# A change to a kernel

A Trainium2 kernel in raw Bass. Each change is traced through the code before it is run; then its result is given, and at the end why.

## The inputs

From the reference program:

~~~python
D_MODEL = 1024
BATCH = 1
SEQ = 256
DEPTH = 2
CTX_LEN = 256
GRID_W = 64
W_A = D_MODEL // 4
A_GROUPS = 4
A_CHUNK = 128
W_B = D_MODEL // 4
CONV_W = 3
HEAD_DIM = 64
W_C = D_MODEL // 2
N_HEADS = W_C // HEAD_DIM
N_KV = 2
WINDOW = 128
BLOCK = 128
MIX_WIDTH = W_A + W_B + W_C
ROPE_BASE = 10000.0
QUARTER = HEAD_DIM // 4
ATTN_SCALE = HEAD_DIM ** -0.5
EPS = 1e-6
SPLITS = (W_A, 2 * W_A, 2 * W_A + W_B, 2 * W_A + 2 * W_B, 2 * W_A + 3 * W_B,
          2 * W_A + 3 * W_B + W_C, 2 * W_A + 3 * W_B + W_C + N_KV * HEAD_DIM)
KV_START = 2 * W_A + 3 * W_B + W_C
IN_COLS = KV_START + 2 * N_KV * HEAD_DIM
N_EXPERTS = 16
N_GROUPS = 4
EXPERTS_PER_GROUP = N_EXPERTS // N_GROUPS
TOP_K = 2
D_EXPERT = 512
kernel_name = "hybrid_parallel_mixer_diffusion_trunk"
_drawn_inputs = setup_inputs
def setup_inputs(seed: int = 0) -> dict:
    key = jax.random.key(seed)
    ks = jax.random.split(key, 24)
    f32 = jnp.float32
    def nrm(k, shape, s):
        return jax.random.normal(k, shape, f32) * s
    return {
        "x": nrm(ks[0], (BATCH, SEQ, D_MODEL), 1.0),
        "c": nrm(ks[1], (BATCH, D_MODEL), 1.0),
        "ctx": nrm(ks[2], (BATCH, CTX_LEN, D_MODEL), 1.0),
        "c_ctx": nrm(ks[3], (D_MODEL,), 1.0),
        "w_mod": nrm(ks[4], (DEPTH, D_MODEL, 6 * D_MODEL), 0.5 * D_MODEL ** -0.5),
        "b_mod": nrm(ks[5], (DEPTH, 6 * D_MODEL), 0.02),
        "norm1_g": 1.0 + nrm(ks[6], (DEPTH, D_MODEL), 0.02),
        "norm2_g": 1.0 + nrm(ks[7], (DEPTH, D_MODEL), 0.02),
        "w_in": nrm(ks[8], (DEPTH, D_MODEL, IN_COLS), D_MODEL ** -0.5),
        "gmlp_g": 1.0 + nrm(ks[9], (DEPTH, W_A), 0.02),
        "w_s": nrm(ks[10], (DEPTH, A_GROUPS, A_CHUNK, A_CHUNK), A_CHUNK ** -0.5),
        "b_s": nrm(ks[11], (DEPTH, A_GROUPS, A_CHUNK), 0.02),
        "conv_w": nrm(ks[12], (DEPTH, CONV_W, W_B), CONV_W ** -0.5),
        "attn_sink": nrm(ks[13], (DEPTH, N_HEADS), 0.5),
        "w_out": nrm(ks[14], (DEPTH, MIX_WIDTH, D_MODEL), MIX_WIDTH ** -0.5),
        "router_w": nrm(ks[15], (D_MODEL, N_EXPERTS), D_MODEL ** -0.5),
        "router_b": nrm(ks[16], (N_EXPERTS,), 0.01),
        "w_gate": nrm(ks[17], (DEPTH, N_EXPERTS, D_MODEL, D_EXPERT), D_MODEL ** -0.5),
        "w_up": nrm(ks[18], (DEPTH, N_EXPERTS, D_MODEL, D_EXPERT), D_MODEL ** -0.5),
        "w_down": nrm(ks[19], (DEPTH, N_EXPERTS, D_EXPERT, D_MODEL), D_EXPERT ** -0.5),
        "final_g": 1.0 + nrm(ks[20], (D_MODEL,), 0.02),
    }
def setup_inputs(seed=0):
    import zlib
    import numpy as np
    out = dict(_drawn_inputs(seed))
    spreads = {}
    factors = {'gmlp_g': 6.049, 'b_s': 8.0, 'attn_sink': 21.756, 'final_g': 8.779}
    for name, (base, spread) in spreads.items():
        noise = np.random.default_rng([zlib.crc32(name.encode()), seed]).standard_normal(out[name].shape)
        drawn = base * np.exp(spread * noise) if base else spread * noise
        out[name] = __import__('jax').numpy.asarray(drawn.astype(out[name].dtype))
    for name, factor in factors.items():
        out[name] = (out[name] * factor).astype(out[name].dtype)
    return out
~~~

## The kernel

This version passes the check below. Parts that the changes do not touch are left out, as marked.

~~~python
from contextlib import ExitStack
import numpy as np
import concourse.bass as bass
from concourse import mybir
F32 = mybir.dt.float32
I32 = mybir.dt.int32
U32 = mybir.dt.uint32
ALU = mybir.AluOpType
ACT = mybir.ActivationFunctionType
AX = mybir.AxisListType.X
P = 128
MB = 1 << 20
# ... lines 13 to 15 left out
SLOTS = 32
# ... lines 17 to 23 stand in the diff
    tok = np.arange(2 * P, dtype=np.float32)
    inv = (ROPE_BASE ** (-np.arange(quarter, dtype=np.float32) / quarter)).astype(np.float32)
# ... lines 26 to 28 left out
    sin2 = np.stack([-sin, sin], axis=2).reshape(2, P, head_dim)
    i, j = np.arange(P)[:, None], np.arange(P)[None, :]
# ... lines 31 to 37 stand in the diff
    i, j = np.arange(P)[:, None], np.arange(P)[None, :]
    before = (np.arange(n_experts)[None, :] < np.arange(n_experts + 1)[:, None]).reshape(1, -1)
    return np.concatenate([i < j, np.ones((P, P)), np.tile(before, (P, 1))], axis=1).astype(np.float32)
class Stage:
    def __init__(self, sem, total):
        self.sem, self.total = sem, total
    def at(self, layer, n):
        return layer * self.total + n
# ... lines 46 to 56 left out
        self.eng, self.sem, self.n = eng, sem, 0
# ... lines 58 to 61 left out
    def link(self, ins):
        self.eng.wait_ge(self.sem, self.inc(ins))
def hybrid_trunk(nc, x, c, ctx, c_ctx, w_mod, b_mod, norm1_g, norm2_g, w_in, gmlp_g, w_s, b_s,
                 conv_w, attn_sink, w_out, router_w, router_b, w_gate, w_up, w_down, final_g,
                 consts, rconsts, out):
    DEPTH, D, _ = w_mod.shape
    KD = D // P
    W_A = gmlp_g.shape[1]
    A_GROUPS = w_s.shape[1]
    NH = attn_sink.shape[1]
    HD = 64
    NKV = 2
    W_C = NH * HD
# ... lines 75 to 81 left out
    NE = w_gate.shape[1]
    FE = w_gate.shape[3]
    KF = FE // P
    NX, NALL = 2, 4
    MODW = 6 * D
    NTILE = 2 * NALL * P // SLOTS + 2 * NE + 4
    AHEAD = P // SLOTS
    Q = D // AHEAD
    NP = 6 * DEPTH
    HK = KD // 2
    MH = D // 2
# ... lines 93 to 98 stand in the diff
            return es.enter_context(nc.sbuf_tensor(name, shape, dt))
        def sem(name):
            return es.enter_context(nc.semaphore(name))
        def lsem(name):
            return [sem(f"{name}_{l}") for l in range(DEPTH)]
        mod_d = nc.dram_tensor("mod_rows", [DEPTH, 2, MODW], F32).ap()
        hsort = nc.dram_tensor("h_by_expert", [NTILE * SLOTS, D], F32).ap()
        ysort = nc.dram_tensor("y_by_expert", [NTILE * SLOTS, D], F32).ap()
        SLOT = 2 * KD * FE + KF * D
        big = sb("weight_ring", [P, RING * SLOT])
        xres = sb("residual", [P, NALL, D])
        ybuf = sb("conv_y", [P, D])
        vbuf = sb("gmlp_v", [P, D])
        qkbuf = sb("qk_tokens", [P, NALL * (W_C + 256) + NALL * P])
        qtbuf = sb("q_k_transposed", [P, 4096])
        cst = sb("consts_sb", [P, N_CONST])
        mrow = sb("modulation_sums", [P, MH])
        esum = sb("sink_minus_max", [P, NH])
        wst = sb("w_s_transposed", [P, A_GROUPS, P])
        bsb = sb("b_s_rows", [P, 2, P])
        rwb = sb("router_w_sb", [P, KD, NE])
        mt = sb("layer_columns", [P, 32])
# ... lines 121 to 124 left out
        sinkb = sb("sink_rows", [P, NH])
        nsink = sb("minus_sink", [P, NH])
        rbb = sb("router_b_rows", [P, NE])
        st = sb("row_stats", [P, 6, NALL + 1])
# ... lines 129 to 133 left out
        posf = sb("slot_numbers_f", [P, 2, NALL])
        posi = sb("slot_numbers", [P, 2, NALL], I32)
        wtk = sb("gate_weights", [P, 2, NALL])
        tab = [mrow[0:1, 32 * l:32 * l + 32].bitcast(I32) for l in range(DEPTH)]
# ... lines 138 to 166 left out
        def hr(l, i):
            return work(l, 10240 + 1024 * i, 1024)
# ... lines 169 to 190 left out
        rows = qtbuf[:, 0:P]
# ... lines 192 to 194 left out
        h2 = qtbuf[:, :].rearrange("p (t n) -> p t n", t=NALL)
        hrow = [qkbuf[:, (4 + i) * Q:(5 + i) * Q] for i in range(2)]
        hTe = qkbuf[:, 6 * Q:7 * Q]
        sg = qkbuf[2 * SLOTS:P, 7 * Q:8 * Q]
        ae = qkbuf[0:2 * SLOTS, 7 * Q:8 * Q]
        ysb = [qkbuf[:, (8 + i) * Q:(9 + i) * Q] for i in range(2)]
# ... lines 201 to 210 stand in the diff
        s_x = [sem('s_x'), sem('s_ctx')]
# ... lines 212 to 218 left out
        s_modt, s_modtc = sem("s_modturned"), sem("s_modturned_copied")
# ... lines 220 to 229 stand in the diff
        s_tA = Stage(sem("s_tA"), 4)
# ... lines 231 to 238 left out
        s_kz = Stage(sem("s_kz"), 1)
# ... lines 240 to 243 left out
        s_vn = Stage(sem("s_vn"), 4)
# ... lines 245 to 251 stand in the diff
        s_es = Stage(sem("s_expsink"), 4)
# ... lines 253 to 268 left out
        s_h2V = Stage(sem("s_h2TV"), 4)
# ... lines 270 to 282 stand in the diff
        s_scat = Stage(sem("s_scatter"), 128)
        GATE, UP, DOWN = (0, 2), (1, 3), (4, 5)
        s_we = [[sem(f"s_expert_{r}_{i}") for i in range(6)] for r in range(RING)]
        def weights_at(l, r, use):
# ... lines 287 to 293 stand in the diff
        s_a = lsem('s_a')
# ... lines 295 to 301 stand in the diff
        s_comb = Stage(sem("s_combined"), 4)
        s_fg = sem('s_final_g')
        s_ssf = sem('s_ss_final')
        s_fin = sem('s_final')
        s_out = sem('s_out')
        s_r1, s_r2, s_vs, s_rv = (Stage(sem(n), 4) for n in ("s_root1", "s_root2", "s_vsum", "s_rootv"))
        s_rf = sem("s_root_final")
# ... lines 309 to 349 left out
        N_ROWS = MT_GMLP + 2
        def mod_part(l, s, n):
            return mod_d[l, s, n * D:(n + 1) * D].partition_broadcast(P)
        block = es.enter_context(nc.Block())
        @block.sync
        def _(sp):
# ... lines 356 to 442 left out
            for l in range(DEPTH):
# ... lines 444 to 471 left out
                sp.wait_ge(s_op.sem, s_op.at(l, 2 * NT[l]))
# ... lines 473 to 483 stand in the diff
                    sp.wait_ge(s_scat.sem, s_scat.at(l, 32 * NT[l]))
# ... lines 485 to 492 left out
                if l + 1 < DEPTH:
# ... lines 494 to 496 left out
                    sp.wait_ge(s_d[l], first)
                    for g in GROUPS[:2]:
                        load_win(l + 1, g)
                    sp.wait_ge(s_comb.sem, s_comb.at(l, NT[l]))
# ... lines 501 to 509 stand in the diff
            sp.wait_ge(s_out, 16 * NX)
        @block.gpsimd
        def _(pool):
# ... lines 513 to 528 left out
            for l in range(DEPTH):
# ... lines 530 to 540 left out
                if l == 0:
# ... lines 542 to 546 left out
                    for n in range(NZ):
                        pool.dma_start(hsort[n * P:(n + 1) * P, :], zeros).then_inc(s_hz, 16)
                    for n in range(2 * NE * SLOTS // P, NZ):
                        pool.dma_start(ysort[n * P:(n + 1) * P, :], zeros).then_inc(s_yz, 16)
                for t in range(NT[l]):
                    pool.wait_ge(s_ss2.sem, s_ss2.at(l, t + 1))
                    inv_root(st[:, 3, t:t + 1], st[:, 2, t:t + 1], D).then_inc(s_r2.sem, 1)
# ... lines 554 to 559 stand in the diff
                        pool.indirect_dma_start(
                            out=hsort, out_offset=bass.IndirectOffsetOnAxis(ap=posi[:, k, t:t + 1].bitcast(U32), axis=0),
                            in_=h2[:, t, :], in_offset=None).then_inc(s_scat.sem, 16)
                pool.wait_ge(s_scat.sem, s_scat.at(l, 32 * NT[l]))
                pool.wait_ge(s_tot.sem, s_tot.at(l, 1))
                pairs = pool.value_load(tab[l][0:1, NE + 1:NE + 2], min_val=NE - 2, max_val=NTILE // 2 - 4)
                with pool.Fori(0, pairs) as n:
                    for i in range(2):
# ... lines 568 to 578 stand in the diff
                        pool.indirect_dma_start(
                            out=ybuf2(t, k), out_offset=None, in_=ysort,
                            in_offset=bass.IndirectOffsetOnAxis(ap=posi[:, k, t:t + 1].bitcast(U32), axis=0)).then_inc(s_yg[t].sem, 16)
            for t in range(NX):
                pool.wait_ge(s_ssf, t + 1)
                inv_root(st[:, 1, t:t + 1], st[:, 0, t:t + 1], D).then_inc(s_rf, 1)
        @block.scalar
        def _(act):
# ... lines 587 to 616 left out
            for l in range(DEPTH):
                for t in range(NALL):
                    if l > 0:
                        act.wait_ge(s_comb.sem, s_comb.at(l - 1, t + 1))
                    elif t in (0, NX):
                        act.wait_ge(s_x[t // NX], 16)
                    if t >= 2:
                        act.wait_ge(s_ta.sem, s_ta.at(l, 2 * (t - 1)))
# ... lines 625 to 631 stand in the diff
                    elif t >= 1:
                        columns1(l, t - 1)
                columns1(l, NALL - 1)
                if l == 0:
# ... lines 636 to 642 stand in the diff
                            h = ht(l)[:, k, s * NX * P:(s + 1) * NX * P]
                            ins = nc.scalar.activation(h, h, ACT.Identity, scale=a1t[:, s, k:k + 1], bias=sht[:, s, k:k + 1])
                        ins.then_inc(s_hmA, 1)
                turning = None
                for n, (kind, i, eng) in enumerate(proj_jobs(l)):
# ... lines 648 to 657 left out
                    N = NT[l] * P
# ... lines 659 to 727 left out
                columns2(NT[l] - 1)
# ... lines 729 to 748 stand in the diff
                    store_rows(T - 1, (T - 1) % 2, None if T < 3 else 1)
                act.wait_ge(s_tot.sem, s_tot.at(l, 1))
                pairs = act.value_load(tab[l][0:1, NE + 1:NE + 2], min_val=NE - 2, max_val=NTILE // 2 - 4)
# ... lines 752 to 755 left out
                store_rows(pairs * 2 + 3, 1, pairs + 1)
                for t in range(2):
# ... lines 758 to 765 stand in the diff
            pe.wait_ge(s_cvec, 32)
            pe.transpose(pb[0][:, 0:16], work(0, 9216, 128)[0:16, :], ident[0:16, 0:16]).then_inc(s_ctp, 1)
# ... lines 768 to 780 left out
            def turn_mod(piece):
                pe.wait_ge(s_mr, piece + 1)
                R = 64 + 64 * (piece % 2)
                for b in range(MH // P):
                    mm = pe.transpose(mod_bank(piece)[:, b * P:b * P + R], mrow[0:R, b * P:(b + 1) * P], ident[0:R, 0:R])
                mm.then_inc(s_modt, 1)
            for l in range(DEPTH):
# ... lines 788 to 798 stand in the diff
                        if t >= 2:
                            copied = s_tA if hf == 0 else s_tV
                            pe.wait_ge(copied.sem, copied.at(l, t - 1))
                        for k in range(4):
                            kk = 4 * hf + k
                            mm = pe.transpose(pb[4 + (2 * t + hf) % 4][:, k * P:(k + 1) * P], hr(l, t % 2)[:, kk * P:(kk + 1) * P], ident)
# ... lines 805 to 823 left out
                    turn_h1(0)
# ... lines 825 to 833 stand in the diff
                        inputs_ready(NT[l] - 1)
# ... lines 835 to 839 left out
                            pe.wait_ge(s_pV.sem, s_pV.at(l, evacuated(J, n - 3, "V")))
                    N = cols_of[kind][1]
# ... lines 842 to 874 left out
                pe.wait_ge(s_pV.sem, s_pV.at(l, evacuated(J, len(J), "V")))
# ... lines 876 to 990 left out
                turn_h2(NT[l] - 1)
# ... lines 992 to 998 stand in the diff
                pe.matmul(pb[1][:, 0:W], rc[:, R_BEFORE:R_BEFORE + P], chosen_experts(l)[:, 0:W], start=True, stop=False)
# ... lines 1000 to 1011 stand in the diff
                            arrived(n, 2 * (k // HK), use)
# ... lines 1013 to 1019 stand in the diff
                    pe.wait_ge(s_aT[l], T + 1)
                    pe.wait_ge(s_y[l], T + 1)
                    for k in range(KF):
# ... lines 1023 to 1029 stand in the diff
                    with pe.Fori(lo + 1, hi) as T:
# ... lines 1031 to 1038 stand in the diff
                    for hf in range(2):
                        mm = pe.matmul(pb[6 + hf][:, :], picked[:, t, :], h2[:, t, hf * MH:(hf + 1) * MH], start=(t == 0), stop=(t == NT[l] - 1))
                mm.then_inc(s_first.sem, 1)
# ... lines 1042 to 1053 left out
        def _(dve):
# ... lines 1055 to 1057 left out
            def rows1(l, t):
# ... lines 1059 to 1061 left out
                V.tensor_scalar(hr(l, t % 2), xres[:, t, :], st[:, 1, t:t + 1], None, ALU.mult).then_inc(s_hr.sem, 1)
            def add_mod(piece):
                dve.wait_ge(s_mh, piece + 1)
# ... lines 1065 to 1082 stand in the diff
                if l == 0:
                    ins = V.tensor_copy(ht(l)[:, HK:KD, t * P:(t + 1) * P], bank[:, :].rearrange("p (k t) -> p k t", k=HK))
                else:
                    for k in range(HK):
                        kk = HK + k
                        ins = V.tensor_scalar(ht(l)[:, kk, t * P:(t + 1) * P], bank[:, k * P:(k + 1) * P],
# ... lines 1089 to 1101 left out
            for l in range(DEPTH):
                J = proj_jobs(l)
                N = NT[l] * P
# ... lines 1105 to 1192 left out
                def conv_step(n):
# ... lines 1194 to 1202 left out
                    elif op == 2:
                        link(V.scalar_tensor_tensor(out=yj[:, :, 0:255], in0=zj[:, :, 1:256], scalar=w[2], in1=yj[:, :, 0:255],
                                                    op0=ALU.mult, op1=ALU.add))
# ... lines 1206 to 1212 stand in the diff
                        dve.wait_ge(s_pt.sem, s_pt.at(l, i + 1))
# ... lines 1214 to 1280 left out
                T_, B = NT[l], NT[l] * NE // 4
                W = NT[l] * NE
# ... lines 1283 to 1309 left out
                link(V.tensor_reduce(gsum[:, 0:B], posm[:, 0:W].rearrange("p (b j) -> p b j", j=4), AX, ALU.add))
                rank(gone, gsum, T_)
# ... lines 1312 to 1326 stand in the diff
                link(V.tensor_reduce(nt_e, more, AX, ALU.add))
# ... lines 1328 to 1339 stand in the diff
                link(V.tensor_reduce(posf[:, 1, 0:T_], t3(posm), AX, ALU.max))
# ... lines 1341 to 1384 stand in the diff
                    dve.wait_ge(s_gu[l], T + 1)
                    first_rows(T + 1)
                    product(T)
                    if T > 0:
                        dve.wait_ge(s_d[l], T)
# ... lines 1390 to 1412 left out
                        columns1(l + 1, t)
            l = DEPTH - 1
# ... lines 1415 to 1421 stand in the diff
_OUTS = [((1, 256, 1024), "float32")]
# ... lines 1423 to 1442 left out
~~~

## The check

Each version is built for the chip and then run in the instruction-level simulator with its race detector on. The run must end, and the outputs must be finite and agree with the reference within bounds. A version can fail by a data race, a semaphore race, a deadlock, NaN or inf, wrong values, a read of memory that it has not written, or a refusal by the build. The simulator fills memory that was never written with NaN and refuses most reads of bytes that still belong to an earlier tile.

## Change 1, to the kernel above

~~~diff
--- before.py
+++ after.py
@@ -17,7 +17,8 @@
 RING = 3
 MASKED = -1e30
 C_ID, C_COS, C_SIN, C_MASK, C_FOLD, C_COUNT = 0, 128, 256, 384, 640, 656
-N_CONST = 788
+C_PLACE = 788
+N_CONST = 789
 R_BEFORE, R_ONES, R_PREFIX = 0, 128, 256
 def shape_constants(head_dim):
     quarter = head_dim // 4
@@ -31,7 +32,7 @@
     consts = np.concatenate([
         np.eye(P), cos2[0], cos2[1], sin2[0], sin2[1],
         np.where(j > i, MASKED, 0.0), np.where(i > j, MASKED, 0.0),
-        (i % 32 == np.arange(16)), np.tile(np.arange(P + 4), (P, 1)),
+        (i % 32 == np.arange(16)), np.tile(np.arange(P + 4), (P, 1)), i % SLOTS + 1,
     ], axis=1).astype(np.float32)
     return consts
 def router_constants(n_experts):
@@ -93,6 +94,7 @@
     FIRST = 4
     NZ = NTILE * SLOTS // P
     NT = [NALL if l < DEPTH - 1 else NX for l in range(DEPTH)]
+    LEAST = [2 if n == NALL else 1 for n in NT]
     es = ExitStack()
     with es:
         def sb(name, shape, dt=F32):
@@ -201,10 +203,32 @@
         aTe = qkbuf[:, 2 * Q:2 * Q + P]
         picked = qkbuf[:, 0:2 * Q].rearrange("p (t s) -> p t s", t=NALL)
         zeros = qkbuf[:, 2560:3584]
+        place_diag = qkbuf[:, 0:512]
+        gate_diag = qkbuf[:, 1024:1536]
+        hits = qkbuf[:, 1024:1536].rearrange("p (k t) -> p k t", k=2)
+        onehot = qkbuf[:, 640:704].rearrange("p (t s) -> p t s", t=NX)
+        equal = qkbuf[:, 704:832].rearrange("p (k t s) -> p k t s", k=2, t=NX)
+        ones = qkbuf[:, 832:960]
+        place_rows = qkbuf[:, 2304:2816].rearrange("p (k t) -> p k t", k=2)
+        gate_rows = qkbuf[:, 2816:3328].rearrange("p (k t) -> p k t", k=2)
+        spread = qkbuf[:, 3328:3584]
+        g2q = ybuf[:, 0:Q]
+        place = mt[:, 30:31]
+        def final_x(t):
+            return sums[:, :].rearrange("p (j t n) -> p t j n", j=AHEAD, t=NX)[:, t]
+        def quarters_of(ap):
+            return ap.rearrange("p (j n) -> p j n", j=AHEAD)
+        def gate_bank(l):
+            return pb[0 if l + 1 < DEPTH else 1]
+        def down_bank(l):
+            return pb[4 if l + 1 < DEPTH else 0]
         def in_blocks(ap, n):
             return ap.rearrange("p (i b) -> p b i", b=n)
         ident = cst[:, C_ID:C_ID + P]
-        pb = [es.enter_context(nc.psum_tensor(f"bank{i}", [P, 512], F32)) for i in range(8)]
+        pb = [es.enter_context(nc.psum_tensor(f"bank{i}", [P, 512], F32)) for i in range(2)]
+        sums = es.enter_context(nc.psum_tensor("bank2to5", [P, 2048], F32))
+        pb += [sums[:, i * 512:(i + 1) * 512] for i in range(4)]
+        pb += [es.enter_context(nc.psum_tensor(f"bank{i}", [P, 512], F32)) for i in (6, 7)]
         s_const = sem('s_const')
         s_rw = sem('s_router_weights')
         s_cvec = sem('s_cvec')
@@ -220,10 +244,8 @@
         s_esum = Stage(sem("s_sink_minus_max"), 4)
         s_row = Stage(sem("s_rows"), 64)
         s_small = Stage(sem("s_small"), 96)
-        s_mtp = Stage(sem("s_mtp"), 1)
-        s_mt = Stage(sem("s_mt"), 1)
-        s_wsp = Stage(sem("s_wsp"), 1)
-        s_wst = Stage(sem("s_wst"), 1)
+        s_rowsp = Stage(sem('s_rows_turned'), 2)
+        s_cols = Stage(sem('s_w_s_sink_columns'), 3)
         s_ss = Stage(sem("s_ss"), 4)
         s_hr = Stage(sem("s_hr"), 4)
         s_ta = Stage(sem("s_ta"), 8)
@@ -245,7 +267,6 @@
         s_gp = Stage(sem("s_gatep"), 2)
         s_gm = Stage(sem("s_gmlp"), 4)
         s_conv = Stage(sem("s_conv"), 2)
-        s_nsink = Stage(sem("s_nsink"), 1)
         s_sc = Stage(sem("s_scores"), 32)
         s_nm = Stage(sem("s_max"), 32)
         s_ex = Stage(sem("s_exp"), 32)
@@ -270,13 +291,10 @@
         s_rc = Stage(sem("s_rconst"), 16)
         s_lq = Stage(sem("s_logit_quarters"), 4)
         s_lqc = Stage(sem("s_logit_quarters_copied"), 4)
-        s_lg = Stage(sem("s_logits"), 4)
+        s_lg = Stage(sem("s_logits_prefix"), 5)
         s_sig = Stage(sem("s_sigmoid"), 1)
-        s_msk = Stage(sem("s_mask"), 1)
-        s_pre = Stage(sem("s_prefix"), 1)
+        s_route = Stage(sem('s_mask_tiles_weights'), 3)
         s_slot = Stage(sem("s_slot_numbers"), 1)
-        s_pos = Stage(sem("s_pos"), 1)
-        s_tab = Stage(sem("s_first_tiles"), 1)
         s_tot = Stage(sem("s_tile_total"), 1)
         s_zeros = sem('s_zeros')
         s_hz = sem('s_hsort_zero')
@@ -287,7 +305,7 @@
             return (l * len(range(r, NE, RING)) + use) * 16
         s_pick = Stage(sem('s_first_rows_chosen'), 4)
         s_first = Stage(sem('s_first_rows_picked'), 1)
-        s_hrow = [lsem(f's_hrow_{i}') for i in range(2)]
+        s_hrow = [sem(f's_hrow_{i}') for i in range(2)]
         s_hT = lsem('s_hT')
         s_gu = lsem('s_gateup')
         s_si = lsem('s_silu')
@@ -295,7 +313,15 @@
         s_aT = lsem('s_aT')
         s_d = lsem('s_down')
         s_y = lsem('s_y')
-        s_yd = [lsem(f's_ystored_{i}') for i in range(2)]
+        s_yd = [sem(f's_ystored_{i}') for i in range(2)]
+        s_oh = sem('s_tile_onehot')
+        s_pk = sem('s_tile_rows_picked')
+        s_diag = sem('s_diagonals')
+        s_bc, s_bcA = sem('s_token_rows'), sem('s_token_rows_copied')
+        s_sp = sem('s_spread_matrix')
+        s_sum = sem('s_tile_summed')
+        s_ch = sem('s_dve_tile_chain')
+        s_g2q = sem('s_g2_quarters')
         s_g2 = Stage(sem("s_g2"), 32)
         s_yg = [Stage(sem(f"s_ygather_{t}"), 32) for t in range(NALL)]
         s_yl = Stage(sem("s_ylow_scaled"), 4)
@@ -473,11 +499,17 @@
                 load_expert(l, 1, l + 1, DOWN)
                 sp.wait_ge(s_h2.sem, s_h2.at(l, NT[l]))
                 sp.wait_ge(s_modw[1], 32 * n_stored(6 * l + 6, 1))
-                for s in range(NT[l] // 2):
-                    sp.dma_start(vbuf[:, :] if s == 0 else ybuf[:, :], mod_part(l, s, 5)).then_inc(s_g2.sem, 16)
+                if l + 1 < DEPTH:
+                    for s in range(NT[l] // 2):
+                        sp.dma_start(vbuf[:, :] if s == 0 else ybuf[:, :], mod_part(l, s, 5)).then_inc(s_g2.sem, 16)
+                else:
+                    for j in range(AHEAD):
+                        sp.dma_start(g2q[j * SLOTS:(j + 1) * SLOTS, :],
+                                     mod_d[l, 0, 5 * D + j * Q:5 * D + (j + 1) * Q].partition_broadcast(SLOTS)).then_inc(s_g2q, 16)
+                    sp.dma_start(vbuf[:, :], final_g.partition_broadcast(P)).then_inc(s_fg, 16)
                 window.limit = 2 * MB
                 load_expert(l, 2, l + 2, [i for i in range(4) if i not in early])
-                sp.wait_ge(s_pos.sem, s_pos.at(l, 1))
+                sp.wait_ge(s_route.sem, s_route.at(l, 3))
                 load_expert(l, 2, l + 2, DOWN)
                 if l + 1 < DEPTH:
                     sp.wait_ge(s_first.sem, s_first.at(l, 1))
@@ -501,9 +533,6 @@
                     for g in GROUPS[2:]:
                         load_win(l + 1, g)
                     load_wout(l + 1)
-                else:
-                    sp.wait_ge(s_scat.sem, s_scat.at(l, 32 * NT[l]))
-                    sp.dma_start(qtbuf[:, 0:D], final_g.partition_broadcast(P)).then_inc(s_fg, 16)
             for t in range(NX):
                 sp.wait_ge(s_fin, t + 1)
                 sp.dma_start(out[0, t * P:(t + 1) * P, :], hr(DEPTH - 1, t)).then_inc(s_out, 16)
@@ -554,6 +583,11 @@
                 if l == 0:
                     pool.wait_ge(s_hz, 16 * NZ)
                     pool.wait_ge(s_yz, 16 * (NZ - 2 * NE * SLOTS // P))
+                if l + 1 == DEPTH:
+                    nc.gpsimd.memset(ones, 1.0)
+                    nc.gpsimd.memset(spread, 0.0).then_inc(s_sp, 1)
+                    nc.gpsimd.memset(ysb[0], 0.0).then_inc(s_y[l], 1)
+                    continue
                 pool.wait_ge(s_slot.sem, s_slot.at(l, 1))
                 for t in range(NT[l]):
                     for k in range(2):
@@ -568,11 +602,10 @@
                         pool.wait_ge(s_hT[l], n * 2 + (3 + i))
                         for q in range(AHEAD):
                             pool.dma_start(hrow[i][q * SLOTS:(q + 1) * SLOTS, :],
-                                           hsort[bass.ds((n * 2 + (AHEAD + i)) * SLOTS, SLOTS), q * Q:(q + 1) * Q]).then_inc(s_hrow[i][l], 16)
-                if l + 1 < DEPTH:
-                    nc.gpsimd.memset(qtbuf[:, 2048:4096], 0.0).then_inc(s_kz.sem, 1)
+                                           hsort[bass.ds((n * 2 + (AHEAD + i)) * SLOTS, SLOTS), q * Q:(q + 1) * Q]).then_inc(s_hrow[i], 16)
+                nc.gpsimd.memset(qtbuf[:, 2048:4096], 0.0).then_inc(s_kz.sem, 1)
                 for i in range(2):
-                    pool.wait_ge(s_yd[i][l], pairs * 64 + 128)
+                    pool.wait_ge(s_yd[i], pairs * 64 + 128)
                 pool.sem_inc(s_pool_passed, 1)
                 for t in range(NT[l]):
                     for k in range(2):
@@ -625,7 +658,7 @@
                     nc.scalar.activation(hr(l, t % 2), xres[:, t, :], ACT.Square, accum_out=st[:, 0, t:t + 1]).then_inc(s_ss.sem, 1)
                     if l > 0 and t == 0:
                         scale_low(l - 1, 2)
-                        act.wait_ge(s_mt.sem, s_mt.at(l, 1))
+                        act.wait_ge(s_cols.sem, s_cols.at(l, 3))
                         columns1(l, 0)
                     elif l > 0 and t == 1:
                         scale_low(l - 1, 3)
@@ -636,7 +669,7 @@
                     for piece in range(2):
                         copy_mod(piece)
                         copy_turned(piece)
-                    act.wait_ge(s_mt.sem, s_mt.at(l, 1))
+                    act.wait_ge(s_cols.sem, s_cols.at(l, 3))
                     act.wait_ge(s_tA.sem, s_tA.at(l, NALL))
                     for s in range(2):
                         for k in range(HK):
@@ -729,20 +762,29 @@
                 quarters(NT[l] - 1)
                 act.wait_ge(s_lg.sem, s_lg.at(l, NT[l]))
                 nc.scalar.activation(work(l, rt0, 16 * NT[l]), pb[1][:, 0:16 * NT[l]], ACT.Sigmoid).then_inc(s_sig.sem, 1)
+                def silu(T):
+                    act.wait_ge(s_gu[l], T + 1)
+                    nc.scalar.activation(sg, gate_bank(l)[0:2 * SLOTS, 0:Q], ACT.Silu).then_inc(s_si[l], 1)
+                if l + 1 == DEPTH:
+                    for i, row in enumerate((place_rows, gate_rows)):
+                        act.wait_ge(s_bc, i + 1)
+                        nc.scalar.copy(row, pb[7][:, :].rearrange("p (k t) -> p k t", k=2)).then_inc(s_bcA, 1)
+                    act.wait_ge(s_route.sem, s_route.at(l, 2))
+                    total = act.value_load(tab[l][0:1, NE:NE + 1], min_val=NE, max_val=NTILE - 8)
+                    with act.Fori(0, total) as T:
+                        silu(T)
+                    continue
                 act.sem_inc(s_y[l], 1)
                 act.wait_ge(s_yz, 16 * (NZ - 2 * NE * SLOTS // P))
-                def silu(T):
-                    act.wait_ge(s_gu[l], T + 1)
-                    nc.scalar.activation(sg, pb[0][0:2 * SLOTS, 0:Q], ACT.Silu).then_inc(s_si[l], 1)
                 def store_rows(T, i, stored):
                     act.wait_ge(s_d[l], T + 1)
                     if stored is not None:
-                        act.wait_ge(s_yd[i][l], stored * 64)
-                    nc.scalar.copy(ysb[i], pb[4][:, 0:Q]).then_inc(s_y[l], 1)
+                        act.wait_ge(s_yd[i], stored * 64)
+                    nc.scalar.copy(ysb[i], down_bank(l)[:, 0:Q]).then_inc(s_y[l], 1)
                     act.wait_ge(s_y[l], T + 2)
                     tile_rows = slice(T * SLOTS, (T + 1) * SLOTS) if isinstance(T, int) else bass.ds(T * SLOTS, SLOTS)
                     for q in range(AHEAD):
-                        act.dma_start(ysort[tile_rows, q * Q:(q + 1) * Q], ysb[i][q * SLOTS:(q + 1) * SLOTS, :]).then_inc(s_yd[i][l], 16)
+                        act.dma_start(ysort[tile_rows, q * Q:(q + 1) * Q], ysb[i][q * SLOTS:(q + 1) * SLOTS, :]).then_inc(s_yd[i], 16)
                 silu(0)
                 for T in range(1, AHEAD):
                     silu(T)
@@ -758,8 +800,8 @@
                     scale_low(l, t)
             l = DEPTH - 1
             for t in range(NX):
-                act.wait_ge(s_comb.sem, s_comb.at(l, t + 1))
-                nc.scalar.activation(hr(l, t), xres[:, t, :], ACT.Square, accum_out=st[:, 0, t:t + 1]).then_inc(s_ssf, 1)
+                act.wait_ge(s_sum, total + 1)
+                nc.scalar.activation(quarters_of(hr(l, t)), final_x(t), ACT.Square, accum_out=st[:, 0, t:t + 1]).then_inc(s_ssf, 1)
         @block.tensor
         def _(pe):
             pe.wait_ge(s_const, 16)
@@ -788,11 +830,11 @@
                 J = proj_jobs(l)
                 def turn_small():
                     pe.wait_ge(s_row.sem, s_row.at(l, 64))
-                    pe.transpose(pb[2][:, 0:N_ROWS], rows[0:N_ROWS, :], ident[0:N_ROWS, 0:N_ROWS]).then_inc(s_mtp.sem, 1)
+                    pe.transpose(pb[2][:, 0:N_ROWS], rows[0:N_ROWS, :], ident[0:N_ROWS, 0:N_ROWS]).then_inc(s_rowsp.sem, 1)
                     pe.wait_ge(s_small.sem, s_small.at(l, 96))
                     for h in range(A_GROUPS):
                         mm = pe.transpose(pb[3][:, h * P:(h + 1) * P], ws_raw[:, h, :], ident)
-                    mm.then_inc(s_wsp.sem, 1)
+                    mm.then_inc(s_rowsp.sem, 1)
                 def turn_h1(t):
                     pe.wait_ge(s_hr.sem, s_hr.at(l, t + 1))
                     for hf in range(2):
@@ -825,9 +867,9 @@
                 for n, (kind, i, _) in enumerate(J):
                     bank = pb[n % 4]
                     if n == 0:
-                        pe.wait_ge(s_mt.sem, s_mt.at(l, 1))
+                        pe.wait_ge(s_cols.sem, s_cols.at(l, 3))
                     if n == 3:
-                        pe.wait_ge(s_wst.sem, s_wst.at(l, 1))
+                        pe.wait_ge(s_cols.sem, s_cols.at(l, 1))
                     if kind in ("q", "kv", "v"):
                         inputs_ready(i)
                     elif kind == "c" and i == 0:
@@ -992,7 +1034,13 @@
                 fold(NT[l] - 2)
                 logits(NT[l] - 1)
                 fold(NT[l] - 1)
-                pe.wait_ge(s_msk.sem, s_msk.at(l, 1))
+                def start_sums(j):
+                    pe.matmul(pb[2 + j][:, :].rearrange("p (t n) -> p t n", t=NX), ident, xres[:, 0:NX, j * Q:(j + 1) * Q],
+                              start=True, stop=False)
+                if l + 1 == DEPTH:
+                    start_sums(0)
+                    start_sums(1)
+                pe.wait_ge(s_route.sem, s_route.at(l, 1))
                 pe.wait_ge(s_rc.sem, s_rc.at(l, 16))
                 rc = work(l, 9216, 528)
                 W = (NT[l] + 1) * NE
@@ -1000,12 +1048,12 @@
                 for u in range(1, NT[l] + 1):
                     mm = pe.matmul(pb[1][:, u * NE:W], rc[:, R_ONES:R_ONES + P], chosen_experts(l)[:, 0:W - u * NE],
                                    start=False, stop=(u == NT[l]))
-                mm.then_inc(s_pre.sem, 1)
+                mm.then_inc(s_lg.sem, 1)
                 def arrived(n, part, use):
                     pe.wait_ge(s_we[n % RING][part], use * 16 + weights_at(l, n % RING, 0))
                 def gate_up(T, n, use, first):
                     pe.wait_ge(s_hT[l], T + 1)
-                    if not isinstance(T, int):
+                    if LEAST[l] == 2 and not isinstance(T, int):
                         pe.wait_ge(s_a[l], T)
                     for k in range(KD):
                         if first and k % HK == 0:
@@ -1013,7 +1061,7 @@
                             arrived(n, 2 * (k // HK) + 1, use)
                         for g in range(4):
                             w, f = (wgate(n), wup(n))[g // 2], (g % 2) * P
-                            mm = pe.matmul(pb[0][32 * g:32 * g + 32, 0:Q].rearrange("p (c f) -> p c f", c=2), hTe[:, k * SLOTS:(k + 1) * SLOTS],
+                            mm = pe.matmul(gate_bank(l)[32 * g:32 * g + 32, 0:Q].rearrange("p (c f) -> p c f", c=2), hTe[:, k * SLOTS:(k + 1) * SLOTS],
                                            w[:, k, :].rearrange("p (c f) -> p c f", c=2)[:, :, f:f + P], start=(k == 0), stop=(k == KD - 1), tile_position=(0, 32 * g))
                     mm.then_inc(s_gu[l], 1)
                 def down(T, n, use, first):
@@ -1023,7 +1071,7 @@
                         if first and k % 2 == 0:
                             arrived(n, 4 + k // 2, use)
                         for g in range(4):
-                            mm = pe.matmul(pb[4][32 * g:32 * g + 32, 0:Q], aTe[:, k * SLOTS:(k + 1) * SLOTS],
+                            mm = pe.matmul(down_bank(l)[32 * g:32 * g + 32, 0:Q], aTe[:, k * SLOTS:(k + 1) * SLOTS],
                                            wdown(n)[:, k, g * Q:(g + 1) * Q], start=(k == 0), stop=(k == KF - 1), tile_position=(0, 32 * g))
                     mm.then_inc(s_d[l], 1)
                 def later_tiles(lo, hi, n, use):
@@ -1031,8 +1079,49 @@
                         gate_up(T, n, use, False)
                         down(T - 1, n, use, True)
                 def first_tile_index(e):
-                    return pe.value_load(tab[l][0:1, e:e + 1], min_val=2, max_val=NTILE - 8)
-                pe.wait_ge(s_tab.sem, s_tab.at(l, 1))
+                    return pe.value_load(tab[l][0:1, e:e + 1], min_val=1, max_val=NTILE - 8)
+                def pick(T):
+                    pe.wait_ge(s_oh, T + 1)
+                    for t in range(NX):
+                        for j in range(AHEAD):
+                            mm = pe.matmul(pb[6][32 * j:32 * j + 32, 0:Q], onehot[:, t, :], h2[:, t, j * Q:(j + 1) * Q],
+                                           start=(t == 0), stop=(t == NX - 1), tile_position=(0, 32 * j))
+                    mm.then_inc(s_pk, 1)
+                def add_to_sums(T, last):
+                    pe.wait_ge(s_sp, T + 2)
+                    pe.wait_ge(s_y[l], T + 2)
+                    for t in range(NX):
+                        for j in range(AHEAD):
+                            mm = pe.matmul(pb[2 + j][:, t * Q:(t + 1) * Q], spread[32 * j:32 * j + 32, t * P:(t + 1) * P], ysb[0][32 * j:32 * j + 32, :],
+                                           start=False, stop=last and t == NX - 1, tile_position=(32 * j, 0))
+                    mm.then_inc(s_sum, 1)
+                def token_rows(i, diag):
+                    pe.wait_ge(s_diag, i + 1)
+                    if i > 0:
+                        pe.wait_ge(s_bcA, i)
+                    pe.matmul(pb[7][:, :], ones, diag, start=True, stop=True).then_inc(s_bc, 1)
+                if l + 1 == DEPTH:
+                    start_sums(2)
+                    start_sums(3)
+                    pe.wait_ge(s_route.sem, s_route.at(l, 2))
+                    hi = first_tile_index(1)
+                    pick(0)
+                    pe.wait_ge(s_sp, 1)
+                    token_rows(0, place_diag)
+                    token_rows(1, gate_diag)
+                    lo = 0
+                    for e in range(NE):
+                        with pe.Fori(lo, hi) as T:
+                            gate_up(T, l + e, e // RING + 1, True)
+                            add_to_sums(T - 1, False)
+                            pick(T + 1)
+                            down(T, l + e, e // RING + 1, True)
+                        lo = hi
+                        if e + 2 <= NE:
+                            hi = first_tile_index(e + 2)
+                    add_to_sums(hi - 1, True)
+                    continue
+                pe.wait_ge(s_route.sem, s_route.at(l, 2))
                 hi = first_tile_index(1)
                 for t in range(NT[l]):
                     pe.wait_ge(s_pick.sem, s_pick.at(l, t + 1))
@@ -1065,18 +1154,18 @@
                 a = 64 * (piece % 2)
                 V.tensor_tensor(mrow[a:a + 64, :], mrow[a:a + 64, :], mod_bank(piece)[a:a + 64, :], ALU.add).then_inc(s_mr, 1)
             def layer_columns(l):
-                dve.wait_ge(s_mtp.sem, s_mtp.at(l, 1))
+                dve.wait_ge(s_rowsp.sem, s_rowsp.at(l, 1))
                 link(V.tensor_copy(mt[:, 0:N_ROWS], pb[2][:, 0:N_ROWS]))
-                dve.wait_ge(s_wsp.sem, s_wsp.at(l, 1))
-                V.tensor_copy(wst[:, :, :], pb[3][:, :].rearrange("p (h q) -> p h q", h=A_GROUPS)).then_inc(s_wst.sem, 1)
-                V.tensor_scalar(nsink[:, :], sinkb[:, :], -1.0, None, ALU.mult).then_inc(s_nsink.sem, 1)
+                dve.wait_ge(s_rowsp.sem, s_rowsp.at(l, 2))
+                V.tensor_copy(wst[:, :, :], pb[3][:, :].rearrange("p (h q) -> p h q", h=A_GROUPS)).then_inc(s_cols.sem, 1)
+                V.tensor_scalar(nsink[:, :], sinkb[:, :], -1.0, None, ALU.mult).then_inc(s_cols.sem, 1)
                 both = lambda a: mt[:, a:a + KD].unsqueeze(1).broadcast_to([P, 2, KD])
                 dve.wait_ge(s_modtc, n_turned(6 * l + 2))
                 link(V.tensor_tensor(a1s[:, :, :], modt[:, l, 1, :, :], both(MT_BIAS + KD), ALU.add))
                 link(V.tensor_tensor(sht[:, :, :], modt[:, l, 0, :, :], both(MT_BIAS), ALU.add))
                 V.scalar_tensor_tensor(out=a1t[:, :, :], in0=a1s[:, :, :], scalar=1.0, in1=both(MT_N1),
-                                       op0=ALU.add, op1=ALU.mult).then_inc(s_mt.sem, 1)
-                dve.wait_ge(s_mt.sem, s_mt.at(l, 1))
+                                       op0=ALU.add, op1=ALU.mult).then_inc(s_cols.sem, 1)
+                dve.wait_ge(s_cols.sem, s_cols.at(l, 3))
             def columns1(l, t):
                 dve.wait_ge(s_ta.sem, s_ta.at(l, 2 * t + 2))
                 bank, s = pb[4 + (2 * t + 1) % 4], t // NX
@@ -1206,7 +1295,7 @@
                     else:
                         V.tensor_tensor(mixt(l)[:, 2 + j, 0:N], mixt(l)[:, 2 + j, 0:N], yc[:, j, 0:N], ALU.mult).then_inc(s_conv.sem, 1)
                 S = steps(l)
-                dve.wait_ge(s_nsink.sem, s_nsink.at(l, 1))
+                dve.wait_ge(s_cols.sem, s_cols.at(l, 2))
                 def copy_pt(i):
                     if i >= 0 and pt_engine(i) == "V":
                         n = keys(S[i][0])[1]
@@ -1312,15 +1401,15 @@
                 link(V.tensor_scalar(gone[:, 0:B], gone[:, 0:B], 1.0, None, ALU.is_lt))
                 V.scalar_tensor_tensor(out=chosen[:, 0:W].rearrange("p (b j) -> p b j", j=4), in0=kept[:, 0:W].rearrange("p (b j) -> p b j", j=4),
                                        scalar=2.0, in1=gone[:, 0:B].unsqueeze(2).broadcast_to([P, B, 4]),
-                                       op0=ALU.is_lt, op1=ALU.mult).then_inc(s_msk.sem, 1)
-                dve.wait_ge(s_msk.sem, s_msk.at(l, 1))
+                                       op0=ALU.is_lt, op1=ALU.mult).then_inc(s_route.sem, 1)
+                dve.wait_ge(s_route.sem, s_route.at(l, 1))
                 link(V.tensor_tensor(gate[:, 0:W], chosen[:, 0:W], score_[:, 0:W], ALU.mult))
                 link(V.tensor_reduce(red[:, 0:T_], t3(gate), AX, ALU.add))
                 link(V.reciprocal(red[:, 0:T_], red[:, 0:T_]))
                 link(V.tensor_tensor(t3(gate), t3(gate), red[:, 0:T_].unsqueeze(2).broadcast_to([P, T_, NE]), ALU.mult))
-                dve.wait_ge(s_pre.sem, s_pre.at(l, 1))
-                k8 = cst[:, C_COUNT + 2:C_COUNT + NT[l] * P // SLOTS]
-                nk = NT[l] * P // SLOTS - 2
+                dve.wait_ge(s_lg.sem, s_lg.at(l, NT[l] + 1))
+                k8 = cst[:, C_COUNT + LEAST[l]:C_COUNT + NT[l] * P // SLOTS]
+                nk = NT[l] * P // SLOTS - LEAST[l]
                 more = cmp_[:, 0:NE * nk].rearrange("p (e k) -> p e k", k=nk)
                 link(V.scalar_tensor_tensor(out=more, in0=k8.unsqueeze(1).broadcast_to([P, NE, nk]), scalar=float(SLOTS),
                                             in1=pb[1][:, W:W + NE].unsqueeze(2).broadcast_to([P, NE, nk]), op0=ALU.mult, op1=ALU.is_lt))
@@ -1328,12 +1417,12 @@
                 dve.wait_ge(s_rc.sem, s_rc.at(l, 16))
                 pf3 = pref.rearrange("p (a b) -> p a b", b=NE)
                 rc3 = work(l, 9216, 528)[:, R_PREFIX:R_PREFIX + (NE + 1) * NE].rearrange("p (a b) -> p a b", b=NE)
-                link(V.scalar_tensor_tensor(out=pf3, in0=nt_e.unsqueeze(1).broadcast_to([P, NE + 1, NE]), scalar=2.0, in1=rc3,
+                link(V.scalar_tensor_tensor(out=pf3, in0=nt_e.unsqueeze(1).broadcast_to([P, NE + 1, NE]), scalar=float(LEAST[l]), in1=rc3,
                                             op0=ALU.add, op1=ALU.mult))
                 link(V.tensor_reduce(start_, pf3, AX, ALU.add))
                 for q in range(2):
                     dve.wait_ge(s_modw[q], 32 * n_stored(NP, q))
-                V.tensor_copy(tab[l][0:1, 0:NE], start_[0:1, 0:NE]).then_inc(s_tab.sem, 1)
+                V.tensor_copy(tab[l][0:1, 0:NE + 1], start_[0:1, :]).then_inc(s_route.sem, 1)
                 link(V.scalar_tensor_tensor(out=t3(posm), in0=start_[:, 0:NE].unsqueeze(1).broadcast_to([P, T_, NE]), scalar=float(SLOTS),
                                             in1=t3(pb[1][:, :]), op0=ALU.mult, op1=ALU.add))
                 link(V.scalar_tensor_tensor(out=posm[:, 0:W], in0=posm[:, 0:W], scalar=1.0, in1=chosen[:, 0:W], op0=ALU.add, op1=ALU.mult))
@@ -1341,44 +1430,93 @@
                 link(V.tensor_reduce(posf[:, 0, 0:T_], t3(posm), AX, ALU.add))
                 link(V.tensor_tensor(t3(himask), t3(posm), posf[:, 1, 0:T_].unsqueeze(2).broadcast_to([P, T_, NE]), ALU.is_equal))
                 link(V.tensor_tensor(posf[:, 0, 0:T_], posf[:, 0, 0:T_], posf[:, 1, 0:T_], ALU.subtract))
-                V.tensor_scalar(posi[:, :, 0:T_], posf[:, :, 0:T_], -1.0, None, ALU.add).then_inc(s_slot.sem, 1)
-                dve.wait_ge(s_slot.sem, s_slot.at(l, 1))
-                counts = cst[:, C_COUNT + 1:C_COUNT + 1 + P]
-                for t in range(T_):
-                    ins = V.tensor_scalar(picked[:, t, :], counts, posf[:, 0, t:t + 1], None, ALU.is_equal)
-                link(ins)
-                for t in range(T_):
-                    V.scalar_tensor_tensor(out=picked[:, t, :], in0=counts, scalar=posf[:, 1, t:t + 1], in1=picked[:, t, :],
-                                           op0=ALU.is_equal, op1=ALU.add).then_inc(s_pick.sem, 1)
-                twos, half_ = cmp_[0:1, 0:NTILE // 2], cmp_[0:1, 64:65]
-                link(V.scalar_tensor_tensor(out=twos, in0=cst[0:1, C_COUNT:C_COUNT + NTILE // 2], scalar=2.0,
-                                            in1=start_[0:1, NE:NE + 1].broadcast_to([1, NTILE // 2]), op0=ALU.mult, op1=ALU.is_lt))
-                link(V.tensor_reduce(half_, twos, AX, ALU.add))
-                V.tensor_scalar(tab[l][0:1, NE + 1:NE + 2], half_, -2.0, None, ALU.add)
-                V.tensor_scalar(tab[l][0:1, NE:NE + 1], half_, 2.0, None, ALU.mult).then_inc(s_tot.sem, 1)
+                def one_hot():
+                    link(V.tensor_tensor(equal, cst[:, C_COUNT + 1:C_COUNT + 1 + SLOTS].unsqueeze(1).unsqueeze(1).broadcast_to([P, 2, NX, SLOTS]),
+                                         posf[:, :, 0:NX].unsqueeze(3).broadcast_to([P, 2, NX, SLOTS]), ALU.is_equal))
+                    return V.tensor_tensor(onehot, equal[:, 0], equal[:, 1], ALU.add)
+                if l + 1 == DEPTH:
+                    one_hot().then_inc(s_oh, 1)
+                    V.tensor_tensor(place_diag.rearrange("p (k t q) -> p k t q", k=2, t=NX), ident.unsqueeze(1).unsqueeze(1).broadcast_to([P, 2, NX, P]),
+                                    posf[:, :, 0:NX].unsqueeze(3).broadcast_to([P, 2, NX, P]), ALU.mult).then_inc(s_diag, 1)
+                    V.tensor_copy(place, cst[:, C_PLACE:C_PLACE + 1])
+                else:
+                    V.tensor_scalar(posi[:, :, 0:T_], posf[:, :, 0:T_], -1.0, None, ALU.add).then_inc(s_slot.sem, 1)
+                    dve.wait_ge(s_slot.sem, s_slot.at(l, 1))
+                    counts = cst[:, C_COUNT + 1:C_COUNT + 1 + P]
+                    for t in range(T_):
+                        ins = V.tensor_scalar(picked[:, t, :], counts, posf[:, 0, t:t + 1], None, ALU.is_equal)
+                    link(ins)
+                    for t in range(T_):
+                        V.scalar_tensor_tensor(out=picked[:, t, :], in0=counts, scalar=posf[:, 1, t:t + 1], in1=picked[:, t, :],
+                                               op0=ALU.is_equal, op1=ALU.add).then_inc(s_pick.sem, 1)
+                    twos, half_ = cmp_[0:1, 0:NTILE // 2], cmp_[0:1, 64:65]
+                    link(V.scalar_tensor_tensor(out=twos, in0=cst[0:1, C_COUNT:C_COUNT + NTILE // 2], scalar=2.0,
+                                                in1=start_[0:1, NE:NE + 1].broadcast_to([1, NTILE // 2]), op0=ALU.mult, op1=ALU.is_lt))
+                    link(V.tensor_reduce(half_, twos, AX, ALU.add))
+                    V.tensor_scalar(tab[l][0:1, NE + 1:NE + 2], half_, -2.0, None, ALU.add)
+                    V.tensor_scalar(tab[l][0:1, NE:NE + 1], half_, 2.0, None, ALU.mult).then_inc(s_tot.sem, 1)
                 link(V.tensor_tensor(posm[:, 0:W], himask[:, 0:W], gate[:, 0:W], ALU.mult))
                 link(V.tensor_tensor(gate[:, 0:W], gate[:, 0:W], posm[:, 0:W], ALU.subtract))
                 link(V.tensor_reduce(wtk[:, 1, 0:T_], t3(posm), AX, ALU.add))
-                V.tensor_reduce(wtk[:, 0, 0:T_], t3(gate), AX, ALU.add).then_inc(s_pos.sem, 1)
+                V.tensor_reduce(wtk[:, 0, 0:T_], t3(gate), AX, ALU.add).then_inc(s_route.sem, 1)
                 def first_rows(T):
                     for q in range(AHEAD):
                         rows_ = pb[6 + q // 2][T * SLOTS:(T + 1) * SLOTS, (q % 2) * Q:(q % 2 + 1) * Q]
                         ins = V.transpose(hTe[q * SLOTS:(q + 1) * SLOTS, :].rearrange("p (b s) -> p b s", b=KD), in_blocks(rows_, KD))
                     ins.then_inc(s_hT[l], 1)
                 def turn_rows(i, loaded):
-                    dve.wait_ge(s_hrow[i][l], loaded * 64)
+                    dve.wait_ge(s_hrow[i], loaded * 64)
                     V.transpose(hTe.rearrange("p (b s) -> p b s", b=KD), in_blocks(hrow[i], KD)).then_inc(s_hT[l], 1)
                 def product(T):
                     dve.wait_ge(s_si[l], T + 1)
-                    if not isinstance(T, int) or T > 0:
+                    if l + 1 == DEPTH:
+                        dve.wait_ge(s_sp, T + 1)
+                    elif not isinstance(T, int) or T > 0:
                         dve.wait_ge(s_aT[l], T)
-                    V.tensor_tensor(ae, sg, pb[0][2 * SLOTS:P, 0:Q], ALU.mult).then_inc(s_a[l], 1)
+                    V.tensor_tensor(ae, sg, gate_bank(l)[2 * SLOTS:P, 0:Q], ALU.mult).then_inc(s_a[l], 1)
                     dve.wait_ge(s_a[l], T + 1)
                 def turn_a():
                     for c in range(2):
                         ins = V.transpose(aTe[c * 2 * SLOTS:(c + 1) * 2 * SLOTS, :].rearrange("p (k s) -> p k s", k=KF),
                                           in_blocks(ae[:, c * P:(c + 1) * P], KF))
                     ins.then_inc(s_aT[l], 1)
+                def turn_picked(T):
+                    dve.wait_ge(s_pk, T + 1)
+                    V.transpose(hTe.rearrange("p (b s) -> p b s", b=KD), in_blocks(pb[6][:, 0:Q], KD)).then_inc(s_hT[l], 1)
+                def chain(ins, value):
+                    ins.then_inc(s_ch, 1)
+                    dve.wait_ge(s_ch, value)
+                def next_one_hot(n):
+                    chain(V.tensor_scalar(posf[:, :, 0:NX], posf[:, :, 0:NX], -float(SLOTS), None, ALU.add), n + 1)
+                    chain(V.tensor_tensor(equal, cst[:, C_COUNT + 1:C_COUNT + 1 + SLOTS].unsqueeze(1).unsqueeze(1).broadcast_to([P, 2, NX, SLOTS]),
+                                          posf[:, :, 0:NX].unsqueeze(3).broadcast_to([P, 2, NX, SLOTS]), ALU.is_equal), n + 2)
+                    V.tensor_tensor(onehot, equal[:, 0], equal[:, 1], ALU.add).then_inc(s_oh, 1)
+                if l + 1 == DEPTH:
+                    dve.wait_ge(s_route.sem, s_route.at(l, 3))
+                    V.tensor_tensor(gate_diag.rearrange("p (k t q) -> p k t q", k=2, t=NX), ident.unsqueeze(1).unsqueeze(1).broadcast_to([P, 2, NX, P]),
+                                    wtk[:, :, 0:NX].unsqueeze(3).broadcast_to([P, 2, NX, P]), ALU.mult).then_inc(s_diag, 1)
+                    turn_picked(0)
+                    dve.wait_ge(s_diag, 2)
+                    next_one_hot(0)
+                    dve.wait_ge(s_route.sem, s_route.at(l, 2))
+                    total = dve.value_load(tab[l][0:1, NE:NE + 1], min_val=NE, max_val=NTILE - 8)
+                    dve.wait_ge(s_bcA, 2)
+                    dve.wait_ge(s_g2q, 16 * AHEAD)
+                    with dve.Fori(0, total) as T:
+                        product(T)
+                        turn_a()
+                        turn_picked(T + 1)
+                        next_one_hot(T * 4 + 2)
+                        for k in range(2):
+                            ins = V.scalar_tensor_tensor(out=hits[:, k], in0=place_rows[:, k], scalar=place, in1=gate_rows[:, k],
+                                                         op0=ALU.is_equal, op1=ALU.mult)
+                        chain(ins, T * 4 + 5)
+                        dve.wait_ge(s_sum, T + 1)
+                        V.tensor_tensor(spread, hits[:, 0], hits[:, 1], ALU.add).then_inc(s_sp, 1)
+                        chain(V.tensor_scalar(place, place, float(SLOTS), None, ALU.add), T * 4 + 6)
+                        dve.wait_ge(s_d[l], T + 1)
+                        V.tensor_tensor(ysb[0], down_bank(l)[:, 0:Q], g2q, ALU.mult).then_inc(s_y[l], 1)
+                    continue
                 dve.wait_ge(s_first.sem, s_first.at(l, 1))
                 first_rows(0)
                 for T in range(AHEAD - 1):
@@ -1415,7 +1553,7 @@
             dve.wait_ge(s_fg, 16)
             for t in range(NX):
                 dve.wait_ge(s_rf, t + 1)
-                V.scalar_tensor_tensor(out=hr(l, t), in0=xres[:, t, :], scalar=st[:, 1, t:t + 1], in1=qtbuf[:, 0:D],
+                V.scalar_tensor_tensor(out=quarters_of(hr(l, t)), in0=final_x(t), scalar=st[:, 1, t:t + 1], in1=quarters_of(vbuf[:, :]),
                                        op0=ALU.mult, op1=ALU.mult).then_inc(s_fin, 1)
 _INS = ["x", "c", "ctx", "c_ctx", "w_mod", "b_mod", "norm1_g", "norm2_g", "w_in", "gmlp_g", "w_s", "b_s", "conv_w",
         "attn_sink", "w_out", "router_w", "router_b", "w_gate", "w_up", "w_down", "final_g"]
~~~

### Trace

1. The diff, hunk by hunk.
   - Constants: column `C_PLACE` = 788 added, `N_CONST` 789. `LEAST` = [2, 1].
   - Views: `place_diag`, `gate_diag`/`hits`, `onehot`, `equal`, `ones`, `place_rows`, `gate_rows`, `spread` in `qkbuf`; `g2q` in `ybuf`; `place` in `mt`; `sums` over banks 2 to 5.
   - Semaphores: `s_rowsp`, `s_cols`, `s_route` and a five-step `s_lg` replace single ones; `s_hrow` and `s_yd` lose their layer index; nine are new.
   - SP: in the last layer `g2q` in quarters, `final_g` into `vbuf`.
   - Pool: last layer does three memsets, then `continue`.
   - ACT: broadcast rows, a `silu` loop, final squares from PSUM.
   - PE: `start_sums`, `pick`, `token_rows`, `add_to_sums`, one loop per expert.
   - DVE: one-hot, diagonals, last-layer loop, final scaling from PSUM.

2. Constants. 656 + 132 = 788, so `i % SLOTS + 1`, shape (128, 1), sits at 788. For layer 1, `nk` = 8 - 1 = 7 and k runs 1..7; with `float(LEAST[l])` an expert gets max(1, ceil(count/32)) tiles. The total over 16 experts lies between 16 and 32, inside `min_val=NE, max_val=NTILE - 8` = 60.

3. Overlap in `qkbuf` (3584 columns, Q = 256). `place_diag` 0:512, `aTe` 512:640, `onehot` 640:704, `equal` 704:832, `ones` 832:960, `gate_diag`/`hits` 1024:1536, `hTe` 1536:1792, `sg`/`ae` 1792:2048, `ysb[0]` 2048:2304, `place_rows` 2304:2816, `gate_rows` 2816:3328, `spread` 3328:3584. Among these views the only alias is `gate_diag` with `hits`. `hits` is written after `dve.wait_ge(s_bcA, 2)`, behind the matmul that reads `gate_diag`. Pool's memsets follow its `s_ss2` waits, after the residual of layer 1.

4. Merged semaphores. `s_route`: mask, table and weights, all from DVE. `s_cols`: three DVE increments; `s_rowsp`: two PE increments. ScalarE and VectorE queues are strict FIFO and matmuls complete in program order by the Trainium skill's PSUM page, so these counts rise in order. `s_lg`: layer 0 gives 4 + 1 = 5, layer 1 reaches 5 + 2 = 7 and then 8, the value of `s_lg.at(l, NT[l] + 1)`. Layer 0 writes `tab` column NE twice; several `link` waits separate those writes.

5. Does each expert loop cover its tiles? e = 0 runs 0..tab[1]; then `lo = hi`, `hi = first_tile_index(e + 2)`. At e = 14 it loads tab[16], now filled by `tab[l][0:1, 0:NE + 1]`. Slot `(l + e) % 3` with use `e // RING + 1` fits: layer 1, e = 0, slot 1 waits for (5 + 1) * 16. SP's reload lines are left out.

6. First trip, T = 0. `s_oh` 1 admits `pick(0)`; `turn_picked(0)` gives `s_hT` 1; `next_one_hot(0)` uses `s_ch` 1, 2 and gives `s_oh` 2. PE runs `gate_up(0)`, then `add_to_sums(-1)`, needing `s_sp` 1 and `s_y` 1: Pool's increments, zeros times zeros. `s_sum` becomes 1. `pick(1)` needs `s_oh` 2, held. `down(0)` needs `s_aT` 1 and `s_y` 1. DVE meets `s_sum` 1 before writing `spread`, and `s_d` 1 before `ysb[0]`. No circular wait.

7. Middle trip, T = 5. `s_ch` targets are 23, 24, 25, 26; T = 4 ended at 22. `add_to_sums(4)` needs `s_sp` 6 and `s_y` 6, set by DVE in T = 4. `spread` is rewritten only after `s_sum` 6, this same `add_to_sums(4)`. `ysb[0]` is rewritten after `s_d` 6, and `down(5)` follows that sum on PE. `turn_picked(6)` waits for `s_pk` 7, behind `gate_up(5)`, so `hTe` is free. `gate_up(6)` waits for `s_hT` 7, behind `product(5)`, so bank 1 and `sg` are free; this replaces the dropped `s_a` wait.

8. Last trip, T = total - 1. `pick(total)` needs `s_oh` total + 1, set in trip total - 2. `add_to_sums(hi - 1, True)` needs `s_sp` and `s_y` of total + 1, set in the last trip. `s_sum` ends at total + 1, exactly ACT's wait.

9. Values. `posf` is one-based; `place` starts at s + 1 on partition 32j + s and grows by 32. `place_diag` is taken before `posf` is decremented, since `next_one_hot(0)` follows `dve.wait_ge(s_diag, 2)`. `ones` times a diagonal spreads each value over all partitions. `spread` row 32j + s therefore holds the gate weight of the token in that slot, and `ysb[0]` holds quarter j times `g2q` quarter j. The residual enters through `ident` with `start=True`.

10. PSUM accumulation. Could row tiles collide? `add_to_sums` sends row tile j only to bank 2 + j, so different row tiles never share a bank. `start_sums` covers the full bank and later matmuls use `start=False`; no other `start=True` touches banks 2 to 5 after it. Gate bank 1 is overwritten only after `s_hT` 1, past DVE's reads of the prefix. In `add_to_sums` only the t = 1 matmuls carry `stop`; on hardware `last_mm` has no observable effect by the Trainium skill's PSUM page.

11. `g2q` and `vbuf` are loaded after `s_h2`; DVE waits for `s_g2q` 64 and `s_fg` 16. `place` at `mt` column 30 may lie over a layer column, but by then layer 1 is past conv and gMLP. The new three-free-dim tensor operands match in shape. No instruction takes two PSUM tensors.

12. The tail. ACT squares `final_x(0)`, then `final_x(1)`, each over banks 2 to 5. Pool answers `s_ssf` 1 with `s_rf` 1, and DVE may then read `final_x(0)` while ACT reads `final_x(1)`. Does a line order them? None does: DVE waits only for `s_rf` 1. The columns are disjoint and both are reads, so no value is at stake as a memory race. The Trainium skill's PSUM page says that ScalarE and VectorE reads in one bank and quadrant at once collide on silicon. Whether the simulator's detector counts two reads is not settled by the printed code. This stays open.

13. Weighing. Semaphore counts, buffer reuse and slot arithmetic close. The one exposed place is step 12, a read against a read in banks 2 to 5, which would be a bank conflict if counted. The riskiest new write, `spread` under a running `add_to_sums`, is closed by `dve.wait_ge(s_sum, T + 1)`. A pass is the likelier forecast, with a bank conflict as the main alternative.

Verdict before the run: it passes the check (chance of passing: 64 in 100).

### Result

The version failed with a data race.

~~~text
PsumBankConflict: PSUM bank conflict (core 0): DVE READ(bank2to5) and the earlier Activation READ(bank2to5) both use PSUM bank 2, partitions 0-31, and nothing orders them: the earlier instruction is Activation instruction #463 and engine DVE is only synchronized with Activation instructions through #462.
Prior Instruction I-1589 : ACT Activation wait:S[s_tile_summed]>=R[Activation_tmp_1584] out=[dt.float32@weight_ring_set+11264:[[36864, 128], [1, 1024]], dt.float32@row_stats_set+1:[[30, 128], [1, 1]]] in=[dt.float32@bank2to5_set+256:[[2048, 128], [512, 4], [1, 256]], 0, 1, 0] func=ActivationFunctionType.Square  update:S[s_ss_final]++1
Current Instruction I-8144 : DVE TensorScalarPtr wait:S[s_root_final]>=1 out=[dt.float32@weight_ring_set+10240:[[36864, 128], [1, 1024]]] in=[dt.float32@bank2to5_set:[[2048, 128], [512, 4], [1, 256]], dt.float32@row_stats_set+5:[[30, 128], [1, 1]], dt.float32@gmlp_v_set:[[1024, 128], [1, 1024]]] op0=AluOpType.mult reverse0=False op1=AluOpType.mult reverse1=False apply_transpose=False is_tensor_scalar_addr=False is_scalar_tensor_tensor=True is_tensor_tensor_scan=False negate_second_output=False  update:S[s_final]++1
~~~

## Trying a fix

Step 12 found this. Activation #463 is the t = 1 square, offset 256 of `bank2to5`; DVE's t = 0 scaling waits for `s_root_final` 1, ordering it only through #462. DVE needs both squares finished; one `s_ssf` wait before the loop supplies that and keeps the PSUM sums.

~~~diff
--- before.py
+++ after.py
@@ -1552,4 +1552,5 @@
             l = DEPTH - 1
             dve.wait_ge(s_fg, 16)
+            dve.wait_ge(s_ssf, NX)
             for t in range(NX):
                 dve.wait_ge(s_rf, t + 1)
~~~

`s_ssf` reaches exactly 2, once per square, so both ScalarE reads of banks 2 to 5 end before either DVE read. ScalarE's squares wait only for `s_sum`, whose last increment needs nothing after DVE's tile loop, so no circle forms. The per-row `s_rf` waits stay for the roots. The error came near the end of the run; the remaining risk is wrong values, or a fault hidden behind it. Chance of passing: 88 in 100.

The patched version passed the check.

The run confirms that the pair is ordered and that no further fault showed behind it; the patched version was not run on a chip. The patch cures the fault: DVE's first scaling now starts after ScalarE's second square. It gives up that overlap, which is the conflict itself, and no part of the change. Waiting for `s_rf` to reach `NX` would have supplied the same order through Pool. The printed lines show no second place to mend.

## Why change 1 failed

The Trainium skill's PSUM page decides the case: a ScalarE read and a VectorE read at once in one bank and 32-partition quadrant raise `PSUM_COLLISION`, disjoint columns included, and colliding readers mostly get wrong data. An overlap on a chip would do harm. Before the change both engines read `xres` in SBUF here, where the bank rule does not apply, so the wait for `s_rf` at `t + 1` was enough.

The trace in hindsight. Step 12 found the exact pair and then left it open: "Whether the simulator's detector counts two reads is not settled by the printed code." The check runs with a race detector, and the PSUM page that the step cites counts reads against reads as collisions, in disjoint columns too. That was reason enough to forecast a failure. The same step's "no value is at stake" is true only of the memory race: on a chip the colliding reads themselves can return wrong data. Step 13 rightly named step 12 as the one exposed place, yet it still forecast a pass over an unordered pair.

Step 11's remark that `place` may lie over a layer column was argued from timing alone; the patched version passed with `place` in that column. The counts of steps 6 to 8 hold.

To carry over. When a change moves an operand from SBUF into PSUM, check every pair of accesses from two different engines, TensorE's writes included, by bank and 32-partition quadrant, reads against reads included. Treat a pair that nothing orders as a conflict: a wait that one iteration's work satisfies does not by itself order the next iteration's read.
